# A change to a kernel

A Trainium2 kernel in raw Bass. Each change is traced through the code before it is run; then its result is given, and at the end why.

## The inputs

From the reference program:

~~~python
D_MODEL = 1024
BATCH = 1
SEQ = 512
DEPTH = 1
GRID_W = 64
CTX_LEN = 256
RET_HEADS = 4
RET_DK = 128
RET_DV = 128
RET_CHUNK = 128
WIN_HEADS = 8
WIN_KV_HEADS = 2
WIN_HEAD_DIM = 64
WINDOW = 128
WIN_BLOCK = 128
NA_HEADS = 8
NA_HEAD_DIM = 64
NA_ROWS_MAX = 8
NA_COLS = 16
N_EXPERTS = 16
EXPERT_HIDDEN = 1024
CAPACITY_FACTOR = 2
N_BRANCHES = 3
N_MOD = 6
ROPE_BASE = 10000.0
EPS = 1e-6
NEG_INF = -1e30
RET_QK = RET_HEADS * RET_DK
RET_V = RET_HEADS * RET_DV
WIN_Q = WIN_HEADS * WIN_HEAD_DIM
WIN_KV = WIN_KV_HEADS * WIN_HEAD_DIM
NA_W = NA_HEADS * NA_HEAD_DIM
IN_SPLITS = (('q_r', RET_QK), ('k_r', RET_QK), ('v_r', RET_V), ('g_r', RET_V),
             ('q_w', WIN_Q), ('k_w', WIN_KV), ('v_w', WIN_KV),
             ('q_n', NA_W), ('k_n', NA_W), ('v_n', NA_W),
             ('gates', N_BRANCHES * D_MODEL))
IN_COLS = 2 * RET_QK + 2 * RET_V + WIN_Q + 2 * WIN_KV + 3 * NA_W + N_BRANCHES * D_MODEL
KV_NAMES = ('k_r', 'v_r', 'k_w', 'v_w', 'k_n', 'v_n')
def setup_inputs(seed=0):
    out = dict(first_inputs(seed))
    for name, value in second_inputs(seed + 1).items():
        if name != "x":
            out[name + "_2"] = value
    return out
def setup_inputs(seed=0):
    import zlib
    import numpy as np
    out = dict(_drawn_inputs(seed))
    spreads = {}
    factors = {'b_mod': 2.985,
     'g_mix': 7.649,
     'g_ffn': 7.759,
     'ret_gn': 8.0,
     'win_sink': 8.0,
     'na_rpb': 8.0,
     'mla_q_norm_2': 8.0,
     'mla_kv_norm_2': 6.026,
     'gla_af_b_2': 5.416,
     'gla_ab_b_2': 5.725,
     'pool_scale_2': 4.481,
     'gla_af_w2_2': 3.973,
     'gla_ab_w2_2': 3.941,
     'gla_norm_2': 4.794}
    for name, (base, spread) in spreads.items():
        noise = np.random.default_rng([zlib.crc32(name.encode()), seed]).standard_normal(out[name].shape)
        drawn = base * np.exp(spread * noise) if base else spread * noise
        out[name] = jnp.asarray(drawn.astype(out[name].dtype))
    for name, factor in factors.items():
        out[name] = (out[name] * factor).astype(out[name].dtype)
    return out
~~~

## The kernel

This version passes the check below. Parts that the changes do not touch are left out, as marked.

~~~python
import concourse.bass as bass
from concourse import mybir
from contextlib import ExitStack
import numpy as np
P = 128
D = 1024
KT = D // P
CTX, SEQ = 256, 512
TOK = CTX + SEQ
TT = TOK // P
EPS = 1e-6
NE, CAP, FF = 16, 64, 1024
# ... lines 13 to 28 left out
PASSES = ("win", "na", ("mla", 0), ("mlac", 0), ("mla", 1))
def window_q_cols(t):
    return np.r_[t * 64:t * 64 + 64, (t + 4) * 64:(t + 4) * 64 + 64]
def stream_plan():
    def cols(w, lead, name, c0, n):
        return [((name, t), w, lead, None, np.arange(c0 + t * P, c0 + t * P + P)) for t in range(n)]
    def rhs(w, lead, name, c0, n, per=2):
# ... lines 36 to 40 left out
    def mod2(l, b):
# ... lines 42 to 54 left out
    for f in range(0, KT, 2):
        for b, w, rows in ((0, "w_ret", None), (1, "w_win", win_rows), (2, "w_na", None)):
            for g in (f, f + 1):
                c0 = B1["gates"] + b * D + g * P
# ... lines 59 to 66 left out
    for l in LAYERS:
# ... lines 68 to 90 left out
        for f in range(0, KT, 2):
            for b, wb in ((0, "w_branch_mla_2"), (1, "w_branch_pool_2"), (2, "w_branch_gla_2")):
                for g in (f, f + 1):
                    c0 = B2["merge"] + b * D + g * P
# ... lines 95 to 127 left out
def constants():
# ... lines 129 to 151 left out
    row, col = (t // 64).astype(f), (t % 64).astype(f)
# ... lines 153 to 193 left out
def program(nc, dram, scratch, out):
# ... lines 195 to 200 left out
    with ExitStack() as ctx:
        def sbuf(name, cols):
            return ctx.enter_context(nc.sbuf_tensor(name, [P, cols], f32))
        with nc.sbuf_tensor("residual", [P, KT * TOK], f32) as R, nc.sbuf_tensor("hidden", [P, KT * TOK], f32) as H:
# ... lines 205 to 216 left out
        with nc.sbuf_tensor("arena", [P, ARENA], f32) as arena:
# ... lines 218 to 220 left out
        psum = ctx.enter_context(nc.psum_tensor("psum", [P, 8 * 512], f32))
        sems = {}
        def sem(name):
            if name not in sems:
                sems[name] = ctx.enter_context(nc.semaphore(name))
            return sems[name]
        psum_free = [sem(f"psum_free{i}") for i in range(3)]
        loaded = [sem(f"weights_loaded{i}") for i in range(NSLOT)]
        psum_full = sem("psum_full")
        group_no = {}
        def cols(*name):
            g = group_no[name]
            return psum[:, (g % 3) * 1024:(g % 3) * 1024 + 1024]
        def C(name, n=None):
            a, b = CCOL[name]
            return con[:, a:b]
# ... lines 237 to 239 left out
        def area(at, n):
            assert at + n <= ARENA, (at, n, ARENA)
            return arena[:, at:at + n]
        def split(ap, **kw):
            (k, v), = kw.items()
            return ap.rearrange(f"p ({k} n) -> p {k} n", **kw)
# ... lines 246 to 263 left out
        sums = small[:, 248:264]
        esink = small[:, 264:280]
        rinv = small[:, 280:296]
# ... lines 267 to 281 left out
        class Eng:
# ... lines 283 to 287 left out
            def next(self, name, n=1):
                self.seen[name] = self.seen.get(name, 0) + n
                return sem(name), self.at(self.seen[name], name)
            def upto(self, name, total):
                self.seen[name] = max(total, self.seen.get(name, 0))
                return sem(name), self.at(total, name)
            def sig(self, name, n=1):
                self.made[name] = self.made.get(name, 0) + n
                self.last = (sem(name), self.made[name], name)
                return sem(name), n
            def read(self, *name):
                g = group_no[name]
                self.last = (psum_free[g % 3], g // 3 + 1, "slot")
                return psum_free[g % 3], 1
            def own(self):
                s, v, key = self.last
                return s, self.at(v, key)
            def written(self, *name):
                return psum_full, self.at(group_no[name] + 1, "groups")
            def taken(self, *name):
                g = group_no[name]
                return psum_free[g % 3], self.at(g // 3 + 1, "slot")
# ... lines 310 to 321 left out
        YA, YB, YC = (area(i * 2048, 2048) for i in range(3))
# ... lines 323 to 335 left out
        WIN = 6144
        wQ = split(area(WIN, 2048), a=4)
        wK, wV = area(WIN + 2048, TOK), split(area(WIN + 2816, TOK), a=TT)
# ... lines 339 to 350 stand in the diff
        mTmp = split(area(MRG + 4 * TOK, 2 * TOK), a=2)
        mMG = split(area(MRG + 8 * TOK, KT * TOK), a=KT)
        mHi = split(arena_parts[:, MRG:MRG + KT * TOK], a=KT)
# ... lines 354 to 376 left out
        def gate_before(f, b, g):
            n = 3 * f + 2 * b + g - f - 4
# ... lines 379 to 392 stand in the diff
        ePG = split(area(XP + 4096, 4096), a=PAIRS)
        eYE = area(XP + 8192, D)
# ... lines 395 to 403 left out
        YG, YM, YP = (split(area(i * 3072, 3072), a=4) for i in range(3))
# ... lines 405 to 422 left out
        M = 6144
        mQ, mK = split(area(M, 6144), a=8), split(area(M + 6144, 6144), a=8)
        mV = split(area(M + 12288, 3072), a=TT)
        MW = M + 15360
        mCos, mSin = area(MW, 512), area(MW + 512, 512)
        mRaw = split(area(G + 21760, 2 * TOK), a=2)
        mKV = area(MW + 1024 + 2 * TOK, TOK)
# ... lines 430 to 434 left out
        pX = area(PB, 2 * (TOK + 32))
        pCnt = split(area(PB + 4096, 4 * TOK), a=4)
# ... lines 437 to 445 stand in the diff
                return (hi - lo + 1) * P, [2 + b for b in range(lo, hi + 1)] + [0, 1]
            if name[0] == "mlac":
                return 0, [0, 1]
            if name == "na":
                return 2 * P, [*COL_PAIRS[qi], 0, 1]
            return SEQ, [2, 3, 4, 5, 0, 1]
        def by_columns(ap):
            return ap.rearrange("p (c r) -> p r c", r=GRID_ROWS)
        def by_rows(ap):
            return ap.rearrange("p (r c) -> p r c", r=GRID_ROWS)
        @block.tensor
        def _(pe):
            E = Eng(pe, "pe")
            state = dict(g=0, tile=0, owed=0, ended=0, token=0)
            def group(*name):
                g = state["g"]
                group_no[name] = g
                state["g"] += 1
                if g >= 3:
                    pe.wait_ge(psum_free[g % 3], E.at(g // 3, "slot"))
                return psum[:, (g % 3) * 1024:(g % 3) * 1024 + 1024]
            def mm(o, lhsT, rhs, start, stop):
                return nc.tensor.matmul(o, lhsT, rhs, start=start, stop=stop)
            def flip(o, a):
                return nc.tensor.transpose(o, a, C("ident")[0:a.shape[0], 0:a.shape[0]])
            def refill(ins):
                if state["owed"]:
                    ins.then_inc(sem("weights_used"), state["owed"])
# ... lines 474 to 499 left out
            def weight_parts(*name):
# ... lines 501 to 503 left out
                pe.wait_ge(sem("tile_split"), i + 1)
# ... lines 505 to 520 left out
            def project_tokens(tiles, name):
                ps = [group(*name, p) for p in range(TT // 2)]
                for i, tile in enumerate(tiles):
# ... lines 524 to 535 left out
                    if i < len(tiles) - 1:
                        ins.then_inc(sem("token_tile_used"), 1)
                        state["token"] += 1
                        split_reader.append((sem("token_tile_used"), state["token"]))
# ... lines 540 to 568 left out
            def spread(name, col, tiles):
                ps = group("rstd", name)
                for t in tiles:
                    ins = mm(ps[:, t * P:(t + 1) * P], rstd[:, col + t:col + t + 1].to_broadcast([P, P]),
                             C("ident"), True, True)
                ins.then_inc(psum_full, 1)
            def statistics(name, tiles):
                pe.wait_ge(*E.next("squares_added", KT - 1))
                token_sums(name, [nRs], tiles)
                pe.wait_ge(*E.next("rstd_ready"))
                spread(name, 0, tiles)
            def rotations(name, rot, src, tiles, M=P):
                for t in tiles:
                    ps = group("rot", *name, t)
# ... lines 583 to 589 stand in the diff
                    ps = group("S", name, i)
                    mms = score(ps, *us[i])
                    for n, (o, a, b, st, sp) in enumerate(mms):
                        ins = mm(o, a, b, st, sp)
                    ins.then_inc(psum_full, 1)
                def turn(i):
                    pe.wait_ge(*E.taken("S", name, i))
                    ps = group("T", name, i)
                    _, tiles = spans(name, us[i][2])
# ... lines 599 to 630 stand in the diff
                    y_hi, y_lo = branch_high(key, b, t), branch_low(key, b, t)
                    half = (384,) * 2 if y_hi.shape[1] == TOK else (512,)
                    for n, (w, y) in enumerate(((hi, y_hi), (hi, y_lo), (lo, y_hi))):
                        for ci, cn in enumerate(half):
                            ins = mm(ps[:, ci * 512:ci * 512 + cn], w[:, t, :], y[:, ci * cn:(ci + 1) * cn],
# ... lines 636 to 685 left out
            def ret_scores(h):
                for pr in range(3):
                    ps = group("rS", h, pr)
                    for i in range(2):
                        kt = 2 * pr + i
# ... lines 691 to 693 left out
            def ret_values(h):
                ps = group("rY", h)
                for pr in range(3):
                    pe.wait_ge(*E.taken("rS", h, pr))
                    n = 3 * h + pr
                    for i in range(2):
                        kt = 2 * pr + i
# ... lines 701 to 746 left out
            def win_score(ps, t, hh, qi):
                L, tiles = spans("win", qi)
# ... lines 749 to 772 left out
            modulation_turn(("mod2", 0), 1)
            def na_score(ps, t, hh, qi):
                q = (nQ, nQb)[hh][:, t, qi * P:(qi + 1) * P]
                k = nK[:, t, :]
                a, b = COL_PAIRS[qi]
# ... lines 778 to 780 left out
                    r = [(ps[:, 256:384], q, k[:, a * P:(a + 1) * P], True, True),
                         (ps[:, 384:512], q, k[:, b * P:(b + 1) * P], True, True)]
                return r + [(ps[:, 512:768], q, k[:, 0:CTX], True, True)]
# ... lines 784 to 790 stand in the diff
            statistics("ffn", range(2, TT))
            pe.wait_ge(*E.next("ffn_hidden_ready", KT))
            for tt in range(4):
                ps = group("HT", tt)
                for k in range(KT):
                    ins = flip(ps[:, k * P:(k + 1) * P], H3[:, k, CTX + tt * P:CTX + (tt + 1) * P])
                ins.then_inc(psum_full, 1)
            pe.wait_ge(*E.next("router_loaded", 16))
            ps = group("router")
            for tt in range(4):
                for k in range(KT):
                    ins = mm(ps[:, tt * NE:(tt + 1) * NE], H3[:, k, CTX + tt * P:CTX + (tt + 1) * P], eWR[:, k, :],
# ... lines 803 to 850 left out
            def pair(tag, named, j, following):
                g = state["g"] - 1
                def combine_step(e, k):
                    if e:
# ... lines 855 to 858 left out
                        mm(psum[:, (6 + f % 2) * 512:(7 + f % 2) * 512], eYE[:, f * P:(f + 1) * P],
                           arena[:, bass.ds(j * SEQ + (XP + 4096 - SEQ), SEQ)], True, True)\
                            .then_inc(sem("combine_product"), 1)
# ... lines 862 to 918 left out
            for l in LAYERS:
# ... lines 920 to 972 left out
                for c in OWN_CHUNKS[l]:
                    QI, QS, KS, QZ = gChunk(c % 2)
# ... lines 975 to 1069 left out
        def _(act):
# ... lines 1071 to 1094 left out
            def high():
# ... lines 1096 to 1104 left out
                act_(parts[:, i % 2, 0, :], ring[:, at:at + 1024], ACT.Copy).then_inc(*E.sig("high_written"))
# ... lines 1106 to 1121 left out
            def shift_in(mod, col, chunks, parted=True):
                for k in range(KT):
                    act.wait_ge(*E.next("scaled_ready"))
                    if chunks is ALL:
                        act_(H3[:, k, 0:CTX], H3[:, k, 0:CTX], ACT.Identity, bias=mod[:, col + k, 1:2])
                    ins = act_(H3[:, k, CTX:TOK], H3[:, k, CTX:TOK], ACT.Identity, bias=mod[:, col + k, 0:1])
# ... lines 1128 to 1132 left out
                    act_(Hhi[:, k, :], H3[:, k, :], ACT.Copy).then_inc(*E.sig("hidden_high"))
            def evac(name, dst, chunks=None, n=None, func=ACT.Copy, rows=(0, P), ahead=False, **kw):
                if ahead:
                    high()
                act.wait_ge(*E.written(*name))
# ... lines 1138 to 1147 stand in the diff
                    col = (t % 2) * 8 + qi * 2 + hh
                    act.wait_ge(*E.next("negmax_ready"))
                    if sink:
                        h = t + 4 * hh
                        act_(esink[:, col:col + 1], negmax[:, col:col + 1], ACT.Exp,
                             bias=Pm("sink")[:, h:h + 1])
                    if i >= 2:
                        act.wait_ge(*E.written("T", name, i - 2))
                    elif before:
                        act.wait_ge(*E.written("T", before, 8 * len(ATT[before]) - 1))
                    act.wait_ge(*E.written("S", name, i))
# ... lines 1159 to 1164 stand in the diff
                        exps(i + 1)
                    if i % 2:
# ... lines 1167 to 1175 stand in the diff
                    act.wait_ge(*E.next("branches_ready", 4))
                for b in parted(key):
                    for t in range(4):
                        act_(branch_high(key, b, t), branch_whole(key, b, t), ACT.Copy)\
# ... lines 1180 to 1190 left out
                act.wait_ge(*E.upto("merged_ready", base + KT))
                v = slice(0, TOK) if chunks is ALL else slice(CTX, TOK)
                for k in range(KT):
                    act_(mHi[:, k, v], mMG[:, k, v], ACT.Copy).then_inc(*E.sig("merged_high"))
# ... lines 1195 to 1232 left out
            act_(tick[:, 0:1], C("eps"), ACT.Copy).then_inc(*E.sig("act_stage_done"))
            for t in range(4):
                evac(("q_w", t), wQ[:, t, :], IMG, scale=0.125, ahead=True)
            evac(("k_w",), tok_view(wK, ALL), ALL, ahead=True)
            evac(("v_w",), wV.rearrange("p a n -> p (a n)"), n=TOK, ahead=True)
            modulation_rows(("mod2", 0), 0)
# ... lines 1239 to 1245 stand in the diff
            act.wait_ge(*E.own())
            far, near = dram["values"][0:448, :], dram["values"][448:SEQ, :]
            for r in range(GRID_ROWS):
                p0 = (r % 2) * 64
                for to, c0, c1 in ((far, 8, 64), (near, 0, 8)):
                    act.dma_start(to.rearrange("(c r) n -> r c n", r=GRID_ROWS)[r, :, :],
                                  nV[p0 + c0:p0 + c1, 2 + r // 2, :]).then_inc(sem("values_saved"), 16)
            for t in range(4):
# ... lines 1254 to 1256 left out
                act_(by_columns(nQ[0:64, t, :]), by_rows(ps[0:64, 0:SEQ]), ACT.Copy, scale=0.125)
                act_(by_columns(nQb[64:128, t, :]), by_rows(ps[64:128, 0:SEQ]), ACT.Copy, scale=0.125)\
                    .then_inc(*E.read("q_n", t))
            act.wait_ge(*E.next("values_saved", 16 * 2 * GRID_ROWS))
            act.dma_start(nV[:, 2:TT, :], dram["values"].rearrange("(a p) n -> p a n", p=P))\
                .then_inc(sem("values_by_columns"), 16)
            for t in range(4):
# ... lines 1264 to 1266 left out
                act_(nK[:, t, 0:CTX], ps[:, 0:CTX], ACT.Copy)
                act_(by_columns(nK[:, t, CTX:CTX + 448]), by_rows(ps[:, 512:1024])[:, :, 8:64], ACT.Copy)
                act_(by_columns(nK[:, t, CTX + 448:TOK]), by_rows(ps[:, 512:1024])[:, :, 0:8], ACT.Copy)\
                    .then_inc(*E.read("k_n", t))
            modulation_rows(("mod2", 0), 1)
# ... lines 1272 to 1278 stand in the diff
            act.wait_ge(*E.next("pool_stage_done"))
            gates(0, IMG)
            img = lambda a: a[:, CTX:TOK]
# ... lines 1282 to 1289 left out
            act_(tick[:, 0:1], C("eps"), ACT.Copy).then_inc(*E.sig("act_stage_done"))
# ... lines 1291 to 1314 left out
            squares(R3, img, before=lambda k: act.wait_ge(*E.next("residual_ready")))
            root("final", pick_tokens(2, 4))
            for l in LAYERS:
                own = ALL if l == 0 else IMG
                view = (lambda a: a) if l == 0 else img
                if l == 0:
                    act.wait_ge(*E.next("ctx2_loaded", 16))
                    squares(R3, before=lambda k: act.wait_ge(*E.next("residual_ready")))
                else:
                    squares(R3, before=lambda k: act.wait_ge(*E.next("residual_updated")))
# ... lines 1325 to 1365 left out
                def chunk_exps(c):
                    QI, QS, KS, _ = gChunk(c % 2)
# ... lines 1368 to 1374 left out
                for c in OWN_CHUNKS[l]:
# ... lines 1376 to 1381 left out
                    act_(y, src, ACT.Copy).then_inc(*E.read("Y", l, c))
# ... lines 1383 to 1386 left out
                base = 8 * l
                for t in range(4):
                    if t >= 2:
                        act.wait_ge(*E.upto("silu_used", base + t - 1))
                    evac(("ggate", l, t), tok_view(SILU[:, t % 2, :], own), own, func=ACT.Silu, ahead=True)
                act.wait_ge(*E.own())
                act_(tick[:, 0:1], C("eps"), ACT.Copy).then_inc(*E.sig("act_stage_done"))
                act.wait_ge(*E.next("dve_stage_done"))
                act.wait_ge(*E.next("pool_stage_done"))
                act_(mKR[64:96, :], gSM[64:96, :], ACT.Copy).then_inc(*E.sig("rope_key_ready"))
# ... lines 1397 to 1405 left out
                root(("kvn", l), pick_tokens(0 if l == 0 else 2, 2 * TT if l == 0 else 2 * TT - 2))
                for h in range(8):
# ... lines 1408 to 1416 stand in the diff
                act.wait_ge(*E.next("pool_stage_done"))
                base = 8 * l + 4
                for t in range(4):
                    if t >= 2:
                        act.wait_ge(*E.upto("silu_used", base + t - 1))
                    evac(("mgate", l, t), tok_view(mSil[:, t % 2, :], own), own, func=ACT.Silu, ahead=True)
                act.wait_ge(*E.next("pads_zero"))
                base = E.seen.get("pooled", 0)
                for g in range(4):
                    if g >= 2:
                        act.wait_ge(*E.upto("pooled", base + g - 1))
# ... lines 1428 to 1431 left out
                    if l == 0:
                        act_(pX[:, x0 + 8:x0 + 8 + CTX], ps[:, 0:CTX], ACT.Copy)
                        act_(pX[:, x0 + 280:x0 + 408], ps[:, CTX:384], ACT.Copy)
                        act_(pX[:, x0 + 408:x0 + 792], ps[:, 512:896], ACT.Copy).then_inc(*E.read("px", l, g))
                    else:
                        act_(pX[:, x0 + 280:x0 + 792], ps[:, 0:SEQ], ACT.Copy).then_inc(*E.read("px", l, g))
                    evac(("pgate", l, g), tok_view(YP[:, g, :], own), own, func=ACT.Silu, ahead=True)
                act.wait_ge(*E.upto("pooled", base + 4))
# ... lines 1440 to 1446 left out
        def _(dve):
# ... lines 1448 to 1457 left out
            def inverse(c0, n):
                dve.wait_ge(*E.next("std_ready"))
                V.reciprocal(rstd[:, c0:c0 + n], rstd[:, c0:c0 + n]).then_inc(*E.sig("rstd_ready"))
# ... lines 1461 to 1491 left out
            def rope(name, x, cos, sin, tmp, mark=True):
# ... lines 1493 to 1497 left out
                tt_(x, x, cos, ALU.mult).then_inc(*E.sig("dve_step"))
# ... lines 1499 to 1502 left out
                    ins.then_inc(*E.sig("rotated"))
                else:
# ... lines 1505 to 1513 stand in the diff
                    col = (t % 2) * 8 + qi * 2 + hh
                    dve.wait_ge(*E.written("S", name, i))
                    ps = cols("S", name, i)
                    nm = negmax[:, col:col + 1]
                    if name == "na":
                        table = (0, 1, 1, 2)[qi] * 2 * P
                        tt_(ps[:, 256:512], ps[:, 256:512], nB[:, 2 * t + hh, table:table + 2 * P], ALU.add)\
# ... lines 1521 to 1523 left out
                    if sink:
                        ins.then_inc(*E.sig("dve_step"))
                        dve.wait_ge(*E.own())
# ... lines 1527 to 1558 stand in the diff
                        maxes(i + 1)
                    if i % 2 == 0:
# ... lines 1561 to 1574 stand in the diff
                    for t in range(4):
                        dve.wait_ge(*E.next("branch_high"))
                        tt_(branch_low(key, b, t), branch_whole(key, b, t), branch_high(key, b, t),
                            ALU.subtract).then_inc(*E.sig("branch_parts"))
                for f in range(0, KT, 2):
                    for b in range(3):
                        for g in (f, f + 1):
# ... lines 1582 to 1585 left out
                            to = o if b == 0 else tok_view(mTmp[:, g % 2, :], chunks)
# ... lines 1587 to 1590 left out
                            if b:
                                ins = tt_(o, o, to, ALU.add)
                                if b == 1:
                                    ins.then_inc(*E.sig("dve_step"))
# ... lines 1595 to 1607 left out
            def gained(gm, mod, gain):
                stt(gm, mod[:, 8:16, :], 1.0, split(Pm(gain), a=KT), ALU.add, ALU.mult).then_inc(*E.sig("dve_step"))
# ... lines 1610 to 1614 left out
            ts_(lt2, Pm("decay"), 0.0, None, ALU.min).then_inc(*E.sig("dve_step"))
            dve.wait_ge(*E.own())
            tt_(lg, lt2, lt1, ALU.subtract).then_inc(*E.sig("dve_step"))
            dve.wait_ge(*E.own())
            ts_(lg[:, 4:8], lg[:, 4:8], -1.0, None, ALU.mult).then_inc(*E.sig("dve_step"))
# ... lines 1620 to 1632 left out
            def exponents(h):
# ... lines 1634 to 1637 left out
                ts_(e, rDist, 0.0, lg[:, h:h + 1], ALU.max, ALU.mult).then_inc(*E.sig("dve_step"))
# ... lines 1639 to 1641 left out
            for h in range(4):
# ... lines 1643 to 1650 left out
                ins.then_inc(*E.sig("dve_step"))
                dve.wait_ge(*E.own())
                for pr in range(3):
# ... lines 1654 to 1658 left out
                    for i in range(2):
                        kt = 2 * pr + i
# ... lines 1661 to 1671 left out
            stt(gmF.rearrange("p (a b) -> p a b", b=1), modA[:, 32:40, 0:1], 1.0,
                       Pm("gffn").rearrange("p (a b) -> p a b", b=1), ALU.add, ALU.mult).then_inc(*E.sig("dve_step"))
# ... lines 1674 to 1680 left out
            V.reciprocal(by_head(rstd), by_head(rstd)).then_inc(*E.sig("rstd_ready"))
# ... lines 1682 to 1697 left out
            dve.wait_ge(sem("rotated"), E.made["rotated"])
            V.tensor_copy(wKb[64:128, :], wK[64:128, :]).then_inc(*E.sig("dve_step"))
# ... lines 1700 to 1741 left out
            V.reciprocal(r16, s16).then_inc(*E.sig("dve_step"))
# ... lines 1743 to 1750 left out
            for n in range(CAP // 8):
                a, b = eW[0:NE, n % 2, :], eW[0:NE, (n + 1) % 2, :]
                V.max(top8[0:NE, :], a).then_inc(*E.sig("dve_step"))
                dve.wait_ge(*E.own())
                V.match_replace(b, top8[0:NE, :], a, -1.0).then_inc(*E.sig("dve_step"))
                dve.wait_ge(*E.own())
            ts_(eM[0:NE, :], eW[0:NE, (CAP // 8) % 2, :], 0.0, None, ALU.is_lt).then_inc(*E.sig("dve_step"))
            dve.wait_ge(*E.own())
            V.memset(eA[0:NE, :], 1.0).then_inc(*E.sig("dve_step"))
            dve.wait_ge(*E.own())
            V.tensor_tensor_scan(eC[0:NE, :], eA[0:NE, :], eM[0:NE, :], 0.0, ALU.mult, ALU.add).then_inc(*E.sig("dve_step"))
            dve.wait_ge(*E.own())
            tt_(eC[0:NE, :], eC[0:NE, :], eM[0:NE, :], ALU.mult).then_inc(*E.sig("dve_step"))
# ... lines 1764 to 1770 left out
            for tt in range(4):
                p3 = split(eP[:, tt, :], a=NE)
                tt_(p3, slots, posn[:, tt, :].unsqueeze(2).to_broadcast([P, NE, CAP]), ALU.is_equal).then_inc(*E.sig("dve_step"))
# ... lines 1774 to 1815 left out
            dve.wait_ge(*E.upto("combined", E.made["combined"]))
# ... lines 1817 to 1841 left out
            for l in LAYERS:
                own = ALL if l == 0 else IMG
                view = (lambda a: a) if l == 0 else (lambda a: a[:, CTX:TOK])
                L = str(l)
                gained(gmB, modB[l], "pre" + L)
                tt_(pgB, modB[l][:, 16:24, :], split(Pm("post" + L), a=KT), ALU.mult).then_inc(*E.sig("dve_step"))
# ... lines 1848 to 1867 left out
                tt_(flat(gLM), flat(gLM), flat(gT1), ALU.subtract).then_inc(*E.sig("dve_step"))
# ... lines 1869 to 1880 left out
                tt_(gTc[:, 12:24, :], end(12, 24, P - 1), gBc[:, 12:24, :], ALU.subtract).then_inc(*E.sig("dve_step"))
                dve.wait_ge(*E.own())
                tt_(flat(gB[:, 2:4, :]), flat(gT1[:, 2:4, :]), flat(gLM[:, 2:4, :]), ALU.add).then_inc(*E.sig("dve_step"))
# ... lines 1884 to 1895 left out
                for d, order in enumerate(SCAN):
                    for n, c in enumerate(order[:-1]):
                        dve.wait_ge(*E.written("U", l, d, c))
                        ps = cols("U", l, d, c)
                        to = order[n + 1]
# ... lines 1901 to 1909 left out
                def chunk_exponents(c):
                    QI, QS, KS, _ = gChunk(c % 2)
# ... lines 1912 to 1921 left out
                    ins.then_inc(*E.sig("dve_step"))
# ... lines 1923 to 1926 left out
                def chunk_products(c):
                    QI, QS, KS, QZ = gChunk(c % 2)
# ... lines 1929 to 1942 left out
                for i in range(2):
                    V.memset(gChunk(i)[3].rearrange("p a s b n -> p (a s b n)"), 0.0).then_inc(*E.sig("dve_step"))
                dve.wait_ge(*E.taken("gq", l, 1))
                chunk_exponents(OWN_CHUNKS[l][0])
                for c in OWN_CHUNKS[l]:
# ... lines 1948 to 1950 left out
                    back = gChunk(c % 2)[1].rearrange("p a n -> p (a n)")
# ... lines 1952 to 1963 left out
                    tt_(gAT, gAT, back, ALU.add).then_inc(*E.sig("chunk_weights"))
# ... lines 1965 to 1970 left out
                V.reciprocal(own_cols(rstd), own_cols(rstd)).then_inc(*E.sig("rstd_ready"))
# ... lines 1972 to 1989 left out
                V.tensor_copy(v, ps[:, q0:q0 + qn]).then_inc(*E.sig("dve_step"))
# ... lines 1991 to 2056 left out
        def _(pool):
            E = Eng(pool, "pool")
            G_ = nc.gpsimd
            pool.dma_start(par[:, :], dram["params"]).then_inc(sem("params_loaded"), 16)
            pool.dma_start(con[:, :], dram["consts"]).then_inc(sem("consts_loaded"), 16)
            pool.dma_start(R3, dram["acts"]).then_inc(sem("residual_loaded"), 16)
            pool.dma_start(rTab, dram["t_ret"]).then_inc(sem("ret_tables_loaded"), 16)
# ... lines 2064 to 2075 left out
            pool.dma_start(area(WIN + 3584, 1024), dram["t_win"]).then_inc(sem("win_tables_loaded"), 16)
            pool.wait_ge(*E.own())
            G_.memset(wKb[0:64, :], 0.0).then_inc(*E.sig("second_keys_padded"))
            pool.wait_ge(*E.own())
            low(2)
            pool.dma_start(nB, split(dram["bias"], h=8)).then_inc(sem("bias_loaded"), 16)
# ... lines 2082 to 2097 left out
            pool.dma_start(R3[:, :, CTX:TOK], dram["acts"][:, :, CTX:TOK]).then_inc(sem("residual_reloaded"), 16)
            pool.dma_start(R3[:, :, 0:CTX], dram["ctx2"]).then_inc(sem("ctx2_loaded"), 16)
# ... lines 2100 to 2104 left out
            pool.dma_start(eWR, dram["router"]).then_inc(sem("router_loaded"), 16)
            for l in LAYERS:
# ... lines 2107 to 2111 left out
                pool.dma_start(scratch, R3).then_inc(sem("residual_saved"), 16)
# ... lines 2113 to 2117 left out
                pool.dma_start(area(MW, 1024), dram["t_mla"]).then_inc(sem("mla_tables_loaded"), 16)
# ... lines 2119 to 2123 left out
                pool.dma_start(pCnt, dram["t_count"]).then_inc(sem("counts_loaded"), 16)
# ... lines 2125 to 2163 left out
                pool.dma_start(R3, scratch).then_inc(sem("residual_reloaded"), 16)
                low(6)
                pool.wait_ge(sem("residual_reloaded"), 16 * (l + 2))
# ... lines 2167 to 2172 left out
        def _(sp):
# ... lines 2174 to 2176 left out
            with sp.Fori(1, rounds) as it:
                for s in range(NSLOT):
                    sp.wait_ge(sem("weights_used"), it * NSLOT + (s + 1 - NSLOT))
                    sp.dma_start(ring[:, s * UNIT:(s + 1) * UNIT], dram["weights"][it * NSLOT + s, :, :])\
                        .then_inc(loaded[s], 16)
            for k in range(KT):
                sp.wait_ge(sem("residual_updated"), KT + k + 1)
                sp.dma_start(out[:, k, :], R3[:, k, CTX:TOK]).then_inc(sem("output_written"), 16)
            sp.wait_ge(sem("output_written"), 16 * KT)
# ... lines 2186 to 2192 left out
    for i, (name, w, lead, rows, cols) in enumerate(plan):
# ... lines 2194 to 2209 left out
def pack_params(x):
    out = np.zeros((P, NPAR), np.float32)
    col = lambda v: v.reshape(-1, P).T
# ... lines 2213 to 2255 left out
~~~

## The check

Each version is built for the chip and then run in the instruction-level simulator with its race detector on. The run must end, and the outputs must be finite and agree with the reference within bounds. A version can fail by a data race, a semaphore race, a deadlock, NaN or inf, wrong values, a read of memory that it has not written, or a refusal by the build. The simulator fills memory that was never written with NaN and refuses most reads of bytes that still belong to an earlier tile. The race detector takes semaphore waits and drains, with what follows from them, as order. Queue order serves between TensorE's matmuls and transposes, except in the row-tile case below; on another engine it does not order a compute instruction's write after an earlier compute instruction's read, whatever the distance. It also counts as data races, when nothing orders them, two engines on one PSUM bank and 32-partition quadrant, reads included; two matmuls from different row tiles of one tiling mode into one bank and quadrant; and two Pool instructions in which different Q7 cores both read or both write the same 16 partitions, the cores being counted from each operand's start partition. A wait on an engine's compute instruction covers its earlier compute instructions. Most reads of SBUF or PSUM bytes last written under another tensor's name are refused, padding included.

## Change 1, to the kernel above

~~~diff
--- before.py
+++ after.py
@@ -339,12 +339,12 @@
         wCos, wSin = area(WIN + 3584, 512), area(WIN + 4096, 512)
         wTmp = area(WIN + 4608, 1024)
         AT1 = WIN + 5632
-        wKb = area(WIN + 9728, TOK)
+        wKb = area(WIN + 10240, TOK)
         NA = 6144
         nQ, nK = split(area(NA, 2048), a=4), split(area(NA + 2048, 3072), a=4)
         nV = split(area(NA + 5120, 3072), a=TT)
         AT2 = NA + 8192
-        nB = split(area(NA + 12288, 6144), h=8)
+        nB = split(area(NA + 12800, 6144), h=8)
         nQb = split(YC, a=4)
         MRG = 9216
         mSG = split(area(MRG, 4 * TOK), a=4)
@@ -379,14 +379,13 @@
             return n // 2 % 3, 2 * (n // 6) + n % 2
         modB = [split(Pm("bmod2" + str(l)), a=24) for l in LAYERS]
         modRow = {("mod1", b): area(D * b if b < 2 else RET + 19200, D) for b in range(6)}
-        modRow.update({(("mod2", 0), 0): area(WIN + 10496, D), (("mod2", 0), 1): area(AT2, D),
+        modRow.update({(("mod2", 0), 0): area(WIN + 11008, D), (("mod2", 0), 1): area(AT2, D),
                        (("mod2", 0), 2): area(RET + 19200, D)})
         modRow.update({(("mod2", 1), b): area(D * b, D) for b in range(3)})
         nSq = split(area(ARENA - 4 * TOK, 3 * TOK), a=3)
         nRs = area(ARENA - TOK, TOK)
         def attn_area(at):
-            return (split(area(at, 2 * TOK), a=2), split(area(at + 2 * TOK, 2 * TOK), a=2),
-                    split(area(at + 4 * TOK, 1024), a=2))
+            return split(area(at, 2 * TOK), a=2), split(area(at + 2 * TOK, 4 * TOK), a=4)
         XP = 0
         eP = H3[:, :, :].rearrange("p k t -> p (k t)")[:, 0:4096].rearrange("p (t n) -> p t n", t=4)
         eHT = split(area(XP, 4096), a=4)
@@ -437,9 +436,9 @@
         pS = area(PB + 8192, 2 * (TOK + 32))
         pO = split(area(PB + 10240, 4 * TOK), a=4)
         def units(qts):
-            return [(t, hh, qi) for t in range(4) for hh in range(2) for qi in range(len(qts))]
+            return [(t, hh, qi) for t in range(4) for qi in range(len(qts)) for hh in range(2)]
         ATT = {n: range(2) if n[0] == "mlac" else range(4) for n in PASSES}
-        unit_base = {n: sum(8 * len(ATT[m]) for m in PASSES[:i]) for i, n in enumerate(PASSES)}
+        pair_base = {n: sum(4 * len(ATT[m]) for m in PASSES[:i]) for i, n in enumerate(PASSES)}
         def spans(name, qi):
             if name == "win":
                 lo, hi = max(qi - 1, 0), min(qi + 1, 3)
@@ -583,7 +582,7 @@
                     ins = mm(ps[0:M, 0:SEQ], rot[0:M, 0:M], src(t), True, True)
                     ins.then_inc(psum_full, 1)
             def attention(name, score, value, pw):
-                pP, pT, pO_ = pw
+                pP, pT = pw
                 us = units(ATT[name])
                 nq = len(ATT[name])
                 def scores(i):
@@ -599,32 +598,44 @@
                     for b in range(len(tiles)):
                         ins = flip(ps[:, b * P:(b + 1) * P], pP[:, i % 2, b * P:(b + 1) * P])
                     ins.then_inc(psum_full, 1)
-                def outputs(i):
-                    pe.wait_ge(*E.taken("T", name, i))
-                    t, hh, qi = us[i]
-                    o = psum[:, (6 + t % 2) * 512 + qi * P + hh * 64:(6 + t % 2) * 512 + qi * P + hh * 64 + 64]
+                def outputs(m, part):
+                    t, _, qi = us[2 * m]
+                    if part == 0:
+                        for hh in range(2):
+                            pe.wait_ge(*E.taken("T", name, 2 * m + hh))
+                        n = 4 * PASSES.index(name) + t - 1
+                        if qi == 0 and n > 0:
+                            pe.wait_ge(*E.upto("outputs_taken", n))
+                    at = (6 + t % 2) * 512 + qi * P
                     _, tiles = spans(name, qi)
-                    for b, kt in enumerate(tiles):
-                        ins = mm(o, pT[:, i % 2, b * P:(b + 1) * P], value(t, hh, kt), b == 0,
-                                 b == len(tiles) - 1)
-                    ins.then_inc(sem("outputs_done"), 1)
-                def back(t):
-                    pe.wait_ge(*E.next("outputs_scaled"))
-                    ps = group("O", name, t)
+                    n = len(tiles)
+                    for b in range(n // 2) if part == 0 else range(n // 2, n):
+                        for hh in range(2):
+                            ins = mm(psum[64 * hh:64 * hh + 64, at:at + P], value(t, hh, tiles[b]),
+                                     pT[:, (2 * m + hh) % 4, b * P:(b + 1) * P], b == 0, b == n - 1)
+                    if part == 1:
+                        ins.then_inc(sem("outputs_done"), 1)
+                def inverse_sums(t):
+                    pe.wait_ge(*E.next("rinv_ready"))
+                    ps = group("R", name, t)
                     for qi in range(nq):
-                        ins = flip(ps[:, qi * P:(qi + 1) * P], pO_[:, t % 2, qi * P:(qi + 1) * P])
+                        for hh in range(2):
+                            col = (t % 2) * 8 + qi * 2 + hh
+                            ins = mm(ps[64 * hh:64 * hh + 64, qi * P:(qi + 1) * P],
+                                     rinv[:, col:col + 1].to_broadcast([P, 64]), C("ident"), True, True)
                     ins.then_inc(psum_full, 1)
                 scores(0)
                 for i in range(len(us)):
                     if i + 1 < len(us):
                         scores(i + 1)
                     turn(i)
-                    if i >= 1:
-                        outputs(i - 1)
-                    if i >= 2 * nq + 2 and (i - 2) % (2 * nq) == 0:
-                        back((i - 2) // (2 * nq) - 1)
-                outputs(len(us) - 1)
-                back(3)
+                    if i >= 2:
+                        outputs(i // 2 - 1, i % 2)
+                    if i > 2 * nq and i % (2 * nq) == 1:
+                        inverse_sums(i // (2 * nq) - 1)
+                outputs(len(us) // 2 - 1, 0)
+                outputs(len(us) // 2 - 1, 1)
+                inverse_sums(3)
             def branch_product(key, b, g, hi, lo):
                 ps = group("branch", key, b, g)
                 for t in range(4):
@@ -784,7 +795,7 @@
             attention("na", na_score,
                       lambda t, hh, kt: nV[:, kt, (2 * t + hh) * 64:(2 * t + hh) * 64 + 64], attn_area(AT2))
             for n in ("win", "na"):
-                pe.wait_ge(*E.taken("O", n, 3))
+                pe.wait_ge(*E.taken("R", n, 3))
             pe.wait_ge(*E.next("retention_ready", 4))
             merge(0, IMG, [split(Y, a=4) for Y in (YA, YB, YC)], (), src0=CTX)
             w_out(0, lambda f: ("w_out", f), IMG)
@@ -1138,10 +1149,10 @@
                 ps = cols(*name)[rows[0]:rows[1], :]
                 src = ps[:, 0:n] if chunks is None else bank_view(ps, chunks)
                 act_(dst, src, func, **kw).then_inc(*E.read(*name))
-            def attention(name, pw, sink=False, before=None):
-                pP, pT, _ = pw
+            def attention(name, pw, y, col0, sink=False, before=None):
+                pP, pT = pw
                 us = units(ATT[name])
-                base = unit_base[name]
+                nq, base = len(ATT[name]), pair_base[name]
                 def exps(i):
                     t, hh, qi = us[i]
                     L, _ = spans(name, qi)
@@ -1159,6 +1170,13 @@
                     ps = cols("S", name, i)
                     act_(pP[:, i % 2, 0:L + CTX], ps[:, 512 - L:768], ACT.Exp,
                                 bias=negmax[:, col:col + 1], accum_out=sums[:, col:col + 1]).then_inc(*E.read("S", name, i))
+                def collect(t):
+                    act.wait_ge(*E.upto("outputs_done", base + nq * (t + 1)))
+                    at = (6 + t % 2) * 512
+                    to, of = y[:, t, col0:col0 + nq * P], psum[:, at:at + nq * P]
+                    if name == "na":
+                        to, of = by_rows(to), by_columns(of)
+                    act_(to, of, ACT.Copy).then_inc(*E.sig("outputs_taken"))
                 exps(0)
                 for i in range(len(us)):
                     if i + 1 < len(us):
@@ -1167,9 +1185,12 @@
                         act.wait_ge(*E.written("T", name, i))
                         ps = cols("T", name, i)
                         n = len(spans(name, us[i][2])[1]) * P
-                        if base + i > 1:
-                            act.wait_ge(*E.upto("outputs_done", base + i - 1))
-                        act_(pT[:, i % 2, 0:n], ps[:, 0:n], ACT.Copy).then_inc(*E.read("T", name, i))
+                        if base + i // 2 > 1:
+                            act.wait_ge(*E.upto("outputs_done", base + i // 2 - 1))
+                        act_(pT[:, i % 4, 0:n], ps[:, 0:n], ACT.Copy).then_inc(*E.read("T", name, i))
+                    if i > 2 * nq and i % (2 * nq) == 2:
+                        collect(i // (2 * nq) - 1)
+                collect(3)
             def gates(key, chunks):
                 base = E.seen.get("merged_ready", 0)
                 if key != 0:
@@ -1239,7 +1260,7 @@
             high_again()
             act.wait_ge(*E.next("dve_stage_done"))
             act.wait_ge(*E.next("pool_stage_done"))
-            attention("win", attn_area(AT1), sink=True)
+            attention("win", attn_area(AT1), split(YB, a=4), 0, sink=True)
             act.wait_ge(*E.own())
             act_(tick[:, 0:1], C("eps"), ACT.Copy).then_inc(*E.sig("act_stage_done"))
             token_evac(("v_n",), nV)
@@ -1272,7 +1293,7 @@
             high_again()
             act.wait_ge(*E.next("dve_stage_done"))
             act.wait_ge(*E.next("pool_stage_done"))
-            attention("na", attn_area(AT2))
+            attention("na", attn_area(AT2), split(YC, a=4), 0)
             act.wait_ge(*E.own())
             act_(tick[:, 0:1], C("eps"), ACT.Copy).then_inc(*E.sig("act_stage_done"))
             act.wait_ge(*E.next("dve_stage_done"))
@@ -1408,9 +1429,9 @@
                     evac(("uq", l, h), tok_view(mQ[0:96, h, :], own), own, rows=(0, 96), scale=96 ** -0.5)
                 for t in range(TT):
                     evac(("uv", l, t), mV[:, t, :], n=512)
-                attention(("mla", l), attn_area(MW))
+                attention(("mla", l), attn_area(MW), YM, CTX)
                 if l == 0:
-                    attention(("mlac", 0), attn_area(MW), before=("mla", 0))
+                    attention(("mlac", 0), attn_area(MW), YM, 0, before=("mla", 0))
                 act.wait_ge(*E.own())
                 act_(tick[:, 0:1], C("eps"), ACT.Copy).then_inc(*E.sig("act_stage_done"))
                 act.wait_ge(*E.next("dve_stage_done"))
@@ -1505,9 +1526,9 @@
                     ins.then_inc(*E.sig("dve_step"))
                     dve.wait_ge(*E.own())
             def attention(name, pw, y, col0, sink=False):
-                pP, pT, pO_ = pw
+                pP, pT = pw
                 us = units(ATT[name])
-                nq, base = len(ATT[name]), unit_base[name]
+                nq, base = len(ATT[name]), pair_base[name]
                 def maxes(i):
                     t, hh, qi = us[i]
                     L, _ = spans(name, qi)
@@ -1527,32 +1548,24 @@
                         h = t + 4 * hh
                         ins = V.tensor_scalar_min(nm, nm, nsink[:, h:h + 1])
                     ins.then_inc(*E.sig("negmax_ready"))
-                def scale_outputs(t):
+                def invert(t):
                     c0, n = (t % 2) * 8, 2 * nq
                     dve.wait_ge(*E.taken("S", name, 2 * nq * (t + 1) - 1))
                     r = rinv[:, c0:c0 + n]
                     if sink:
                         tt_(r, sums[:, c0:c0 + n], esink[:, c0:c0 + n], ALU.add).then_inc(*E.sig("dve_step"))
                         dve.wait_ge(*E.own())
-                        V.reciprocal(r, r).then_inc(*E.sig("dve_step"))
-                        dve.wait_ge(*E.own())
+                        V.reciprocal(r, r).then_inc(*E.sig("rinv_ready"))
                     else:
-                        V.reciprocal(r, sums[:, c0:c0 + n]).then_inc(*E.sig("dve_step"))
-                        dve.wait_ge(*E.own())
-                    dve.wait_ge(*E.upto("outputs_done", base + 2 * nq * (t + 1)))
-                    dve.wait_ge(*E.own())
-                    if t >= 2:
-                        dve.wait_ge(*E.written("O", name, t - 2))
-                    o = psum[:, (6 + t % 2) * 512:(6 + t % 2) * 512 + nq * P]
-                    tt_(split(pO_[:, t % 2, 0:nq * P], a=n), split(o, a=n),
-                        r.unsqueeze(2).to_broadcast([P, n, 64]), ALU.mult).then_inc(*E.sig("outputs_scaled"))
+                        V.reciprocal(r, sums[:, c0:c0 + n]).then_inc(*E.sig("rinv_ready"))
                 def collect(t):
-                    dve.wait_ge(*E.written("O", name, t))
-                    ps = cols("O", name, t)
-                    to, of = y[:, t, col0:col0 + nq * P], ps[:, 0:nq * P]
+                    dve.wait_ge(*E.written("R", name, t))
+                    ps = cols("R", name, t)
+                    dve.wait_ge(*E.next("outputs_taken"))
+                    o, by = y[:, t, col0:col0 + nq * P], ps[:, 0:nq * P]
                     if name == "na":
-                        to, of = by_rows(to), by_columns(of)
-                    V.tensor_copy(to, of).then_inc(*E.read("O", name, t))
+                        o, by = by_rows(o), by_columns(by)
+                    tt_(o, o, by, ALU.mult).then_inc(*E.read("R", name, t))
                 maxes(0)
                 for i in range(len(us)):
                     if i + 1 < len(us):
@@ -1561,14 +1574,14 @@
                         dve.wait_ge(*E.written("T", name, i))
                         ps = cols("T", name, i)
                         n = len(spans(name, us[i][2])[1]) * P
-                        if base + i > 1:
-                            dve.wait_ge(*E.upto("outputs_done", base + i - 1))
-                        V.tensor_copy(pT[:, i % 2, 0:n], ps[:, 0:n]).then_inc(*E.read("T", name, i))
-                    if i >= 2 * nq + 1 and (i - 1) % (2 * nq) == 0:
-                        scale_outputs((i - 1) // (2 * nq) - 1)
-                    if i >= 2 * nq + 2 and (i - 2) % (2 * nq) == 0:
-                        collect((i - 2) // (2 * nq) - 1)
-                scale_outputs(3)
+                        if base + i // 2 > 1:
+                            dve.wait_ge(*E.upto("outputs_done", base + i // 2 - 1))
+                        V.tensor_copy(pT[:, i % 4, 0:n], ps[:, 0:n]).then_inc(*E.read("T", name, i))
+                    if i >= 2 * nq and i % (2 * nq) == 0:
+                        invert(i // (2 * nq) - 1)
+                    if i > 2 * nq and i % (2 * nq) == 3:
+                        collect(i // (2 * nq) - 1)
+                invert(3)
                 collect(3)
             def merge(key, chunks):
                 for b in parted(key):
~~~

### Trace

1. The diff, hunk by hunk.
   - Layout: `wKb` moves to WIN+10240, `nB` to NA+12800, the mod2 row to WIN+11008. `attn_area` becomes pP (2 slots) and pT (4 slots).
   - `units` puts hh innermost. `pair_base` replaces `unit_base`.
   - PE: `outputs(m, part)` writes banks 6/7 on partition halves by hh. `inverse_sums` opens a group "R". The loop triggers change, and the merge waits on "R".
   - ACT: `collect` copies banks 6/7 into y and signals `outputs_taken`. pT is indexed i % 4. The calls gain y and col0.
   - DVE: `invert` replaces `scale_outputs`. `collect` multiplies y by group R. New triggers `% == 0` and `% == 3`.

2. Space. AT1 = WIN+5632 and six TOK of 768 give 4608, ending at WIN+10240, exactly where `wKb` starts. `wKb` ends at WIN+11008, where the mod2 row starts. AT2 = NA+8192 plus 4608 ends at NA+12800, where `nB` starts, and `nB` ends at NA+18944 = 25088. For MLA, MW+4608 = 26112. The value of ARENA is left out, so the total cannot be formed. No overlap shows in these neighbours.

3. Do the new matmuls have legal operands? `value(...)` is [128, 64] stationary, pT is [128, 128] moving, and the output is 64 partitions starting at 0 or 64 by 128 columns inside one bank. The two hh groups interleave in one bank, but on different quadrants. The Trainium skill (PSUM) states that `first_mm` clears bits over the bank times the written quadrants only, so neither start flag touches the other's bits. The next qi starts in the same quadrants only after the previous pair's last part. K is 128 for both, so there are no differing row tiles. Legal and correct.

4. Could banks 6/7 be overwritten before ACT reads them? With G = 4*pass + t, the previous attention output in the bank is G-2, whose collect is increment number G-1. The wait is `n = 4 * PASSES.index(name) + t - 1` = G-1, for example 1 at G=2 and 7 at G=8. ACT's collect waits for `outputs_done` at base + nq*(t+1): 4 for win t=0, after the fourth pair. The counts agree.

5. Reuse of pT. The copy of unit i into slot i % 4 overwrites unit i-4, pair i//2-2. The wait is `outputs_done` ≥ base + i//2 - 1, which is that pair's increment. At i=8 it needs 3, and PE gives the third at i=7 through `outputs(2, 1)`. Closed, and no cycle arises there.

6. Now the psum groups, which rotate over three slots. PE's `group` waits for group g-3 to have been freed: `pe.wait_ge(psum_free[g % 3], E.at(g // 3, "slot"))`. In the first pass, win, nq=4 and 2*nq=8. `inverse_sums` fires at `i > 2 * nq and i % (2 * nq) == 1`, first at i=9. PE issues:
   - i=8: S9, T8
   - i=9: S10, T9, R0
   - i=10: S11, T10
   - i=11: S12, T11
   
   With R0 as group k, S11 is k+1, T10 is k+2 and S12 is k+3. `outputs` opens no group.

7. Can R0 itself be reached? It waits for `rinv_ready`, given by DVE's `invert(0)` at i=8. Before that DVE needs S9 written, T8 written and `outputs_done` ≥ 3, and then S7 taken by ACT. All are available by PE trip 8. R0's slot was held by T8, which DVE frees in trip 8. R0 is written.

8. Do S11 and T10 get their slots? S11 needs S10 free: ACT does that with `exps(10)` in its trip 9, after DVE's `maxes(10)` in trip 9. T10 needs T9 free: ACT's odd copy in trip 9 does that, with `outputs_done` ≥ 3 met. Both are written. PE then enters trip 11 and calls `scores(12)`, whose group waits for R0 to be freed.

9. Who frees R0? Only DVE's `collect`, through `tt_(o, o, by, ALU.mult).then_inc(*E.read("R", name, t))`. Its trigger is `if i > 2 * nq and i % (2 * nq) == 3`, so first at i=11. The DVE loop body opens with `maxes(i + 1)`, and at i=11 that is `maxes(12)`. It executes `dve.wait_ge(*E.written("S", name, i))` with i=12, that is, `psum_full` past S12's group number. DVE trip 10 runs `maxes(11)` and the copy of T10, with no collect.

10. Is there any escape from this cycle? PE waits for R0's release before any matmul of S12. DVE waits for S12 before the instruction that releases R0. Both queues are in program order, and a semaphore wait on each blocks what follows it. ACT's collect(0) at its trip 10 can finish, since it needs only `outputs_done` = 4, but it touches no psum slot. ACT's trip 10 first calls `exps(11)`, which needs S11 and negmax 11; both exist. ACT then stops at trip 11 in `exps(12)`, waiting for `negmax_ready`. Nobody else increments R0's slot.

11. Does the old schedule show the same shape? There `back` opened its group at i=10 after T10, and DVE collected at i=10 after `maxes(11)`. The sequence O, S12, T11, S13 needed O free only for S13, reached by `maxes(13)` in DVE trip 12. That had slack. The new R is opened one trip earlier and collected one trip later, so it has none. For nq=2 the same arithmetic applies: R0 at PE i=5, S8 is third after it, and DVE collects at i=7 after `maxes(8)`.

12. Other places briefly. `rinv[:, col:col + 1].to_broadcast([P, 64])` against the identity gives rinv per query on 64 partitions, the same form as `spread`. `collect` on DVE orders its read of y by `outputs_taken`. `outputs_taken` and `rinv_ready` each have one incrementing engine.

13. Weighing: space, flags, slots and new handshakes close as far as the printed lines go. The cycle PE (S12 waits for R0) and DVE (R0's read stands behind the wait for S12) is met on every schedule in the first windowed attention pass, before any output is written. The forecast is that the run stops there with all three engines waiting.

Verdict before the run: it deadlocks (chance of passing: 3 in 100).

### Result

The version deadlocked.

~~~text
DeadlockException: Deadlock detected!
simulate(): machine quiescent with 24 timeline(s) still parked — deadlock:
  Core 0: PE waits for ACT, ACT waits for DVE, DVE waits for PE.
  The program has branches, so an instruction said to be still to come may never run.
  Core 0: PE is stuck at I-1634 (Matmult, kernel.py:467): psum_free0 (Sem100) is 32 and must be >= 33. ACT I-13332 (Activation, kernel.py:1171) would add 1, but comes 2 instructions after I-13329, where ACT is stuck; 239 more instructions would add to it.
[cut]
~~~

## Trying a fix

Steps 9 and 10 found this cycle. The message fits it: `psum_free0` stays at 32 because DVE's `collect(0)` has not released R0. The ACT instruction at line 1171 is `exps(12)`, which frees S12 in the same slot. DVE's collect must precede `maxes(12)`.

~~~diff
--- before.py
+++ after.py
@@ -1580,5 +1580,5 @@
                     if i >= 2 * nq and i % (2 * nq) == 0:
                         invert(i // (2 * nq) - 1)
-                    if i > 2 * nq and i % (2 * nq) == 3:
+                    if i > 2 * nq and i % (2 * nq) == 2:
                         collect(i // (2 * nq) - 1)
                 invert(3)
~~~

DVE now collects in trip 10, or trip 6 for nq=2, before the maxes of the unit whose group needs R's slot. R is written at PE's trip 9 or 5. `outputs_taken` comes from ACT's trip 10 or 6, which needs only maxes already done and `outputs_done` 4 or 2, given before R. No new cycle appears. The remaining risk is a race or space fault hidden behind the stop; the traced handshakes and bank counts make that moderate. Chance of passing: 85 in 100.

The patched version passed the check.

The pass confirms that collecting in DVE's trip 10 cures the ring; the patched version was not run on a chip. The collect gives up one trip of distance between R0 and its multiply. "must precede `maxes(12)`" holds while PE opens "R" in trip 9; opening "R" after T10 instead would make S13 the slot's next user, and a collect after `maxes(12)` would then do. "needs only maxes" leaves out that ACT's `exps(11)` first waits for S11 and T9. By the diff's line numbers, line 1171 is the exp activation in `exps`; that it is the one of unit 12 is inferred from the trips.

## Why change 1 failed

The deciding rule, a blocking wait in each engine's in-order stream, follows from the code. The old kernel was protected by opening "O" in PE's trip 10 and collecting it in DVE's trip 10, before S13 needed the slot. A chip would hang too, since the debugging page of the Trainium skill lists unsatisfiable semaphore waits as a hang.

The trace in hindsight. The forecast was right and reached the real cause; steps 6 to 10 decided it. Step 10 has one false statement, "Nobody else increments R0's slot": the slot semaphore is also raised by later users' readers, ACT's exp on S12 among them. They all stand behind the cycle, so the finding holds. The recounts of `outputs_done` (3 at trip 8, 4 by PE trip 9), of `outputs_taken` and of the nq = 2 case agree with the code. In step 13, "before any output is written" holds only for the kernel's own output: PE had finished four pairs in PSUM, and ACT's `collect(0)` could copy them into `YB`. Step 2 left the arena total open because ARENA is left out; the build accepted it, as the program ran in the simulator.

To carry over. When a group in a rotating PSUM slot ring is opened or released in a different loop trip, list the groups issued after it and check that its reader stands, on its own engine, before any wait for the group that reuses its slot or for anything that depends on that group.
